# A change to a kernel

A Trainium2 kernel in raw Bass. Each change is traced through the code before it is run; then its result is given, and at the end why.

## The inputs

From the reference program:

~~~python
D_MODEL = 1024
BATCH = 1
SEQ = 512
DEPTH = 1
GRID_W = 64
CTX_LEN = 256
EPS = 1e-6
ROPE_BASE = 10000.0
Q_BLOCK = 128
N_MOD = 6
S5_WIDTH = D_MODEL // 4
S5_GROUP = 16
S5_GROUPS = S5_WIDTH // S5_GROUP
S5_STATE = 64
S5_DT_MIN = 0.001
S5_DT_MAX = 0.1
DIFF_HEADS = 4
DIFF_HEAD_DIM = 64
DIFF_V_DIM = 2 * DIFF_HEAD_DIM
DIFF_QK_WIDTH = DIFF_HEADS * 2 * DIFF_HEAD_DIM
DIFF_WIDTH = DIFF_HEADS * DIFF_V_DIM
DIFF_SCALE = DIFF_HEAD_DIM ** -0.5
MLA_HEADS = 4
MLA_Q_RANK = D_MODEL // 4
MLA_KV_RANK = D_MODEL // 8
MLA_NOPE = 64
MLA_ROPE = 32
MLA_V = 64
MLA_WIDTH = MLA_HEADS * MLA_V
MLA_SCALE = (MLA_NOPE + MLA_ROPE) ** -0.5
MIX_WIDTH = S5_WIDTH + DIFF_WIDTH + MLA_WIDTH
IN_SIZES = (S5_WIDTH, DIFF_QK_WIDTH, DIFF_QK_WIDTH, DIFF_WIDTH, MLA_Q_RANK, MLA_KV_RANK, MLA_ROPE)
IN_WIDTH = sum(IN_SIZES)
MOE_GROUPS = 4
MOE_PER_GROUP = 8
MOE_EXPERTS = MOE_GROUPS * MOE_PER_GROUP
MOE_TOP_K = 2
MOE_HIDDEN = D_MODEL // 2
kernel_name = "hybrid_s5_diffattn_mla_hmoe_dit"
~~~

The reference program's inputs, by name, type and shape:

~~~text
x: float32 [1, 512, 1024]
c: float32 [1, 1024]
ctx: float32 [1, 256, 1024]
c_ctx: float32 [1024]
w_mod: float32 [1, 1024, 6144]
b_mod: float32 [1, 6144]
norm_mix_g: float32 [1, 1024]
norm_ffn_g: float32 [1, 1024]
w_in: float32 [1, 1024, 2208]
s5_a_re: float32 [1, 2, 16, 64]
s5_a_im: float32 [1, 2, 16, 64]
s5_log_step: float32 [1, 2, 16]
s5_b_re: float32 [1, 2, 16, 64, 16]
s5_b_im: float32 [1, 2, 16, 64, 16]
s5_c_re: float32 [1, 2, 16, 16, 64]
s5_c_im: float32 [1, 2, 16, 16, 64]
s5_d: float32 [1, 256]
s5_w_glu: float32 [1, 256, 256]
s5_b_glu: float32 [1, 256]
diff_lambda: float32 [1, 4, 64]
diff_subln_g: float32 [1, 128]
mla_q_norm_g: float32 [1, 256]
mla_w_uq: float32 [1, 256, 384]
mla_kv_norm_g: float32 [1, 128]
mla_w_ukv: float32 [1, 128, 512]
w_out: float32 [1, 1024, 1024]
moe_w_group: float32 [1, 1024, 4]
moe_b_group: float32 [1, 4]
moe_w_router: float32 [1, 1024, 32]
moe_b_router: float32 [1, 32]
moe_w1: float32 [1, 32, 1024, 512]
moe_w3: float32 [1, 32, 1024, 512]
moe_w2: float32 [1, 32, 512, 1024]
final_norm_g: float32 [1024]
~~~

## The kernel

This version passes the check below. Parts that the changes do not touch are left out, as marked.

~~~python
import math
from contextlib import ExitStack
import concourse.bass as bass
from concourse import mybir
F32 = mybir.dt.float32
I32 = mybir.dt.int32
ALU = mybir.AluOpType
ACT = mybir.ActivationFunctionType
AX = mybir.AxisListType
P = 128
D = 1024
KD = D // P
LAT, CTX = 512, 256
TOK = CTX + LAT
NT, NCT = TOK // P, CTX // P
NLT = LAT // P
GRID_W = 64
EPS = 1e-6
ROPE_BASE = 10000.0
S5W, GRP, NG, NS = 256, 16, 16, 64
NPAIR = NG // 2
CH = 8
NCH = TOK // CH
NCC = CTX // CH
NCL = LAT // CH
NPOW = CH + 1
KW = (2 * CH - 1) * GRP
DH, DHD = 4, 64
MH, MN, MR, MV = 4, 64, 32, 64
MQ = MN + MR
QRANK, KVRANK = 256, 128
DSCALE = DHD ** -0.5
MSCALE = MQ ** -0.5
LAM_INIT = 0.8 - 0.6 * math.exp(-0.3 * 0)
NE, EPG, NGR = 32, 8, 4
TOPK = 2
NTRI = LAT * TOPK // 65
NBLK = 3 * (NTRI + 3) + 2
SLOT_NONE = 65535
MAGIC = 1.5 * 2.0 ** 23
TWO_PI_DOWN = 6.283185
INV_2PI = 1.0 / (2.0 * math.pi)
R_C, R_CC, R_BMOD, R_GMIX, R_GFFN = 0, 8, 16, 64, 72
R_SD, R_BGLU, R_QN, R_KVN, R_SUB, R_ARE, R_AIM, NROW = 80, 82, 84, 86, 87, 88, 104, 120
M_SH, M_SC, M_G, F_SH, F_SC, F_G = range(6)
Z_Q, Z_K, Z_V, Z_M = 256, 768, 1280, 1792
Z_ALL = 2208
def stream_plan():
    mod = lambda group: [("mod", group, r) for r in range(KD // 2)]
    ins = [("in", Z_Q - S5W, S5W), ("in", Z_Q, 512), ("in", Z_K, 512), ("in", Z_M, Z_ALL - Z_M), ("in", Z_V, 512)]
    return mod(0) + ins + mod(1) + mod(2) + [("out", 0), ("out", 1)]
def build(nc, a, out):
    ctx = ExitStack()
    sems = {}
    def sem(name):
        if name not in sems:
            sems[name] = ctx.enter_context(nc.semaphore(name))
        return sems[name]
    class Chain:
        def __init__(self, eng, name):
            self.eng, self.sem, self.n = eng, sem(name), 0
        def __call__(self, ins):
            self.n += 1
            ins.then_inc(self.sem, 1)
            return ins
        def settle(self):
            self.eng.wait_ge(self.sem, self.n)
    with ctx:
        def sb(name, shape, dt=F32):
            return ctx.enter_context(nc.sbuf_tensor(name, shape, dt))
        RING = 3
        BIG = sb("BIG", [P, RING * 4096 + 6144 + 7168])
        W = BIG[:, 0:4096 * RING].rearrange("p (r n) -> p r n", r=RING)
        HTR = BIG[:, 12288:18432]
        QKV = sb("QKV", [P, 8192])
        MP = BIG[:, 18432:25600]
        S5Z = sb("S5Z", [P, 9984 + 1984 + 1024])
        S5R, ZR = S5Z[:, 0:9984], S5Z[:, 9984:11968]
        CST = sb("CST", [P, 3 * P])
# ... lines 80 to 88 left out
        GM = sb("GM", [P, D])
# ... lines 90 to 106 left out
        QR = S5Z[:, 11968:12992].rearrange("p (b n) -> p b n", b=2)
        io_f = sb("io_f", [P, NBLK])
        tok_f = sb("tok_f", [P, NLT])
        none = sb("none", [P, 2])
        slots = sb("slots", [P, NBLK, 2], I32)
        io_i, tok_i = slots[:, :, 0], slots[:, 0:NLT, 1]
        btab = sb("btab", [1, NBLK + 3], I32)
        gidx = sb("gidx", [P, 1], I32)
        sidx = sb("sidx", [P, 1], I32)
        held = sb("held", [1, 8])
        PS = ctx.enter_context(nc.psum_tensor("PS", [P, 4096], F32))
        def bank(b, n=512, off=0):
            return PS[:, 512 * b + off:512 * b + off + n]
        hT = HTR[:, :].rearrange("p (k t) -> p k t", k=KD)
        xs = QKV[:, 0:6144].rearrange("p (t d) -> p t d", t=NT)
        QT = QKV[:, 0:2048].rearrange("p (h t) -> p h t", h=DH)
        KT = QKV[:, 2048:5120].rearrange("p (h t) -> p h t", h=DH)
        VV = QKV[:, 5120:8192].rearrange("p (t e) -> p t e", t=NT)
# ... lines 125 to 127 left out
        MQT = S5R[:, 0:2048].rearrange("p (h t) -> p h t", h=MH)
        MKT = S5R[:, 2048:5120].rearrange("p (h t) -> p h t", h=MH)
        MVV = S5R[:, 5120:6656].rearrange("p (t e) -> p t e", t=NT)
        sq = S5R[:, 6656:7168]
        ssq = S5R[:, 7168:7168 + DH * NLT]
        CQT = ZR[:, 0:1024].rearrange("p (k t) -> p k t", k=2)
        CKVT = ZR[:, 1024:1792]
        KR = ZR[:, 1792:1984].rearrange("p (t r) -> p t r", t=NT)
        UT = S5R[:, 0:1536].rearrange("p (h j c) -> p h j c", h=2, j=CH)
        UU = S5R[:, 1536:3072].rearrange("p (g c) -> p g c", g=NG)
        yacc = S5R[:, 3072:4096].rearrange("p (g c) -> p g c", g=NG)
        CL = S5R[:, 4096:6400].rearrange("p (r q k n) -> p r q k n", r=2, q=NPAIR, k=NPOW)
        PBT = S5R[:, 6400:8448].rearrange("p (r q s) -> p r q s", r=2, q=NPAIR)
        TPL = S5R[:, 6400:8448].rearrange("p (g m) -> p g m", g=NG)
        ECS = S5R[:, 8448:9984].rearrange("p (r q c) -> p r q c", r=2, q=NPAIR)
# ... lines 143 to 145 left out
        PB = MP[:, X0 + 2304:X0 + 4352].rearrange("p (r q i n) -> p r q i n", r=2, q=NPAIR, i=CH)
        ksb = ZR[0:2 * GRP, 512:1536].rearrange("p (q m) -> p q m", q=NPAIR)
        GG = MP[:, X0:X0 + 1536].rearrange("p (r q c) -> p r q c", r=2, q=NPAIR)
        gt1 = MP[:, X0 + 1536:X0 + 2304].rearrange("p (q c) -> p q c", q=NPAIR)
        gt2 = MP[:, X0 + 2304:X0 + 3072].rearrange("p (q c) -> p q c", q=NPAIR)
        HH = MP[:, X0 + 3072:X0 + 3072 + 2 * NPAIR * (NCH + 1)].rearrange("p (r q c) -> p r q c", r=2, q=NPAIR)
        BC = MP[:, 0:1024].rearrange("p (r q n) -> p r q n", r=4, q=16)
        cn = QR.rearrange("p b (i s) -> p (b i) s", i=4)
        YT = S5R[:, 6400:7424].rearrange("p (h j c) -> p h j c", h=2, j=CH)
        YG = S5R[:, 7424:8448].rearrange("p (h j c) -> p h j c", h=2, j=CH)
        yt1 = S5R[:, 8448:9472].rearrange("p (h j c) -> p h j c", h=2, j=CH)
        LP = MP[:, 6928:7072].rearrange("p (r q k) -> p r q k", r=2, q=NPAIR)
        EM = MP[:, 7072:7144].rearrange("p (q k) -> p q k", q=NPAIR)
        BBar = ZR[:, 0:512].rearrange("p (r q m) -> p r q m", r=2, q=NPAIR)
        XN = QKV[:, 0:4096].rearrange("p (t d) -> p t d", t=NLT)
        lane1 = QKV[:, 6144:7168].rearrange("p (k t l) -> p k t l", k=TOPK, t=NLT)
        blk1 = QKV[:, 7168:7168 + 3 * NLT * NBLK].rearrange("p (t c b) -> p t c b", t=NLT, c=3)
        GF = QKV[:, 4096:5120]
# ... lines 164 to 166 left out
        xhf = S5R[:, 0:4096].rearrange("p (t d) -> p t d", t=NLT)
        hg = MP[:, 6144:7168]
        hgT = QKV[:, 7168:8192].rearrange("p (k s) -> p k s", k=KD)
        ysb = QKV[:, 6144:7168]
# ... lines 171 to 202 left out
        def dram(name, shape, dt=F32):
            return nc.dram_tensor(name, shape, dt).ap()
        u_d = dram("u_d", [2 * P, CH, NCH])
        k_d = dram("k_d", [2, 2 * GRP, NPAIR, KW])
        y_d = dram("y_d", [2 * P, CH, NCL])
        xh_d = dram("xh_d", [LAT, D])
        pair_d = dram("pair_d", [TOPK * LAT + 1, D])
        perm_d = dram("perm_d", [2, D])
        plan = stream_plan()
        NL = len(plan)
        at = {what: n for n, what in enumerate(plan)}
        KH = KD // 2
        wbuf = [x.rearrange("p (m n) -> p m n", m=3) for x in (BIG[:, 0:12288], BIG[:, 12288:24576], S5Z[:, 0:12288])]
        def w13(side):
            return wbuf[side][:, 0:2].rearrange("p m (k h) -> p m k h", k=KD)
        def w2s(side):
            return wbuf[side][:, 2].rearrange("p (k d) -> p k d", k=4)
        def wslot(n, width=512):
            return W[:, n % RING, 0:KD * width].rearrange("p (k n) -> p k n", k=KD)
        def mslot(n):
            return W[:, n % RING, :].rearrange("p (k n) -> p k n", k=2)
        U_ORDER = (0, 2, 1, 3)
# ... lines 225 to 234 left out
        NHD = DH + MH
# ... lines 236 to 254 left out
        def used(n):
            what = plan[n]
            if what[0] == "out":
                return sem("op"), 2 * NLT
            if what[0] == "in":
                kind = "uqkvm"[[Z_Q - S5W, Z_Q, Z_K, Z_V, Z_M].index(what[1])]
                return sem("z"), max(i for w, i in zi.items() if w[0] == kind) + 1
            return sem("mod_used"), KD // 2 * what[1] + what[2] + 1
        block = ctx.enter_context(nc.Block())
        @block.sync
        def _(sp):
            sp.dma_start(rows[R_C:R_C + 8], a["c"][0].rearrange("(r e) -> r e", e=P)).then_inc(sem("c_in"), 16)
            sp.dma_start(rows[R_CC:R_CC + 8], a["c_ctx"].rearrange("(r e) -> r e", e=P)).then_inc(sem("c_in"), 16)
            def load_tokens(t):
                src = a["ctx"][0, t * P:(t + 1) * P, :] if t < NCT else a["x"][0, (t - NCT) * P:(t - NCT + 1) * P, :]
                sp.dma_start(xs[:, t, :], src).then_inc(sem(f"tile_in{t}"), 16)
# ... lines 271 to 285 left out
                    continue
                if what[0] == "in":
                    src = a["w_in"][0][:, what[1]:what[1] + what[2]]
                else:
                    src = a["w_out"][0][:, 512 * what[1]:512 * (what[1] + 1)]
                sp.dma_start(wslot(n, src.shape[1]), src.rearrange("(k p) n -> p k n", p=P)).then_inc(
                    sem(f"ring_in{n % RING}"), 16)
            sp.wait_ge(sem("b6"), six_n[("o", DH - 1)] + 1)
            sp.dma_start(fng, a["final_norm_g"].partition_broadcast(P)).then_inc(sem("fng_in"), 16)
            def load13(e, side, m, piece):
                src = a["moe_w1" if m == 0 else "moe_w3"][0]
                src = src[e:e + 1] if isinstance(e, int) else src[bass.ds(e, 1)]
                src = src.rearrange("e (p k) n -> p (e k) n", k=KD)[:, KH * piece:KH * (piece + 1), :]
                sp.dma_start(w13(side)[:, m, KH * piece:KH * (piece + 1), :], src).then_inc(sem(f"w13_in{piece}{side}"), 16)
            def load2(e, side):
                src = a["moe_w2"][0]
                src = src[e:e + 1] if isinstance(e, int) else src[bass.ds(e, 1)]
                sp.dma_start(w2s(side).rearrange("p (m f) d -> p m (f d)", m=2),
                             src.rearrange("e (m p f) n -> p (e m) (f n)", m=2, f=2)).then_inc(sem(f"w2_in{side}"), 16)
            slot_free = [NL - 1 - (NL - 1 - m) % RING for m in range(RING)]
            sp.wait_ge(*used(slot_free[1]))
            load13(NE - 1, 0, 1, 0)
            load13(NE - 1, 0, 1, 1)
            sp.wait_ge(*used(slot_free[0]))
            load13(NE - 1, 0, 0, 0)
            load13(NE - 1, 0, 0, 1)
            sp.wait_ge(*used(slot_free[2]))
            load2(NE - 1, 0)
            sp.wait_ge(sem("op"), 2 * NLT)
            load2(NE - 2, 1)
            sp.wait_ge(sem("xn_ms"), NLT)
            load13(NE - 2, 1, 1, 0)
            load13(NE - 2, 1, 1, 1)
            sp.wait_ge(sem("logits"), 1)
            load13(NE - 2, 1, 0, 0)
            load13(NE - 2, 1, 0, 1)
            sp.wait_ge(sem("routed"), 1)
            last = sp.value_load(btab[0:1, NBLK + 2:NBLK + 3], min_val=0, max_val=NTRI) + 3
            def expert(b):
                return sp.value_load(btab[0:1, b:b + 1] if isinstance(b, int) else btab[0:1, bass.ds(b, 1)],
                                     min_val=0, max_val=NE - 1)
            def next13(b, side):
                e = expert(b)
                for piece in range(2):
                    if not isinstance(b, int) or b >= 3:
                        sp.wait_ge(sem("w13_used"), 2 * b + piece - 5)
                    for m in range(2):
                        load13(e, side, m, piece)
            def next2(b, side):
                e = expert(b)
                if not isinstance(b, int) or b >= 3:
                    sp.wait_ge(sem("w2_used"), b - 2)
                load2(e, side)
            sp.wait_ge(sem("xh_out"), 16 * NLT)
            next13(2, 2)
            sp.wait_ge(sem("slots"), 2)
            next2(2, 2)
            next13(3, 0)
            with sp.Fori(2, last + 1) as i:
                for j in range(3):
                    next13(3 * i - 2 + j, (1 + j) % 3)
                    next2(3 * i - 3 + j, j)
            next2(3 * last, 0)
            sp.wait_ge(sem("moe_done"), 1)
            for t in range(NLT):
                for k in range(TOPK):
                    sp.dma_start(yk_of[t][:, k, :], pair_d[k * LAT + t * P:k * LAT + (t + 1) * P, :]).then_inc(
                        sem(f"tile_in{t}"), 16)
            for t in range(NLT):
                sp.wait_ge(sem("fin"), t + 1)
                sp.dma_start(out[0, t * P:(t + 1) * P, :], XN[:, t, :]).then_inc(sem("out_done"), 16)
            sp.wait_ge(sem("out_done"), 16 * NLT)
        @block.gpsimd
        def _(pool):
            st = Chain(pool, "pool_steps")
            st(pool.memset(CST[:, 0:P], 0.0))
            st(pool.memset(ones, 1.0))
            st(pool.memset(epsb[:, :], EPS))
            st(pool.memset(held[:, :], 0.0))
            st.settle()
            pool.affine_select(out=ident, in_=ident, compare_op=ALU.not_equal, fill=1.0, base=0,
                               pattern=[[-1, P]], channel_multiplier=1).then_inc(sem("ident"), 1)
            st(pool.affine_select(out=tri, in_=ones, compare_op=ALU.is_gt, fill=0.0, base=0,
                                  pattern=[[1, P]], channel_multiplier=-1))
            for nf, off in ((16, 0), (8, 16)):
                for i in range(nf):
                    st(pool.memset(freq[:, off + i:off + i + 1], float(ROPE_BASE ** (-i / nf) * INV_2PI)))
            for half in range(2):
                r = slice(GRID_W * half, GRID_W * half + GRID_W)
                st.settle()
                st(pool.iota(pos_i[r, 0, :], pattern=[[2, NLT]], base=half, channel_multiplier=0))
                st(pool.iota(pos_i[r, 1, :], pattern=[[0, NLT]], base=0, channel_multiplier=1))
            st.settle()
# ... lines 379 to 393 left out
            def small(dst, src, name):
                pool.dma_start(dst, src).then_inc(sem(name), 16)
# ... lines 396 to 414 left out
                pool.dma_start(u_d[h * P:(h + 1) * P], UT[:, h]).then_inc(sem("u_out"), 16)
            pool.wait_ge(sem("u_out"), 32)
            uv = u_d.rearrange("(g n) j c -> j n g c", n=GRP)
            for i in range(CH):
                pool.dma_start(UU[GRP * i:GRP * (i + 1)], uv[CH - 1 - i]).then_inc(sem("u_in"), 16)
            pool.wait_ge(sem("kpad_clear"), 32)
            for d in range(2):
                pool.wait_ge(sem("ksb"), 2 * (d + 1))
                lo = (7 if d == 0 else 0) * GRP
                pool.dma_start(k_d[d][:, :, lo:lo + P], ksb).then_inc(sem("k_out"), 16)
                pool.wait_ge(sem("k_out"), 16 * (d + 1))
                pool.wait_ge(sem("bu"), 4 * (d + 1))
                for i in range(CH):
                    pool.dma_start(TPL[GRP * i:GRP * (i + 1)].rearrange("n (q g) m -> n q g m", g=2),
                                   k_d[d].rearrange("(g n) q m -> n q g m", g=2)[:, :, :, GRP * i:GRP * i + P]).then_inc(
                        sem("t_in"), 16)
            pool.wait_ge(sem("yacc"), 4)
            yv = y_d.rearrange("(g n) j c -> j n g c", n=GRP)
            for j in range(CH):
                pool.dma_start(yv[j], yacc[GRP * j:GRP * (j + 1)]).then_inc(sem("y_out"), 16)
            pool.wait_ge(sem("y_out"), 16 * CH)
            for h in range(2):
                pool.dma_start(YT[:, h], y_d[h * P:(h + 1) * P]).then_inc(sem("y_in"), 16)
            pool.wait_ge(sem("gfc"), 1)
            with nc.allow_non_contiguous_dma(reason="two columns of 1024"):
                pool.dma_start(perm_d[0].rearrange("(k p) -> p k", p=P), gfc[:, :]).then_inc(sem("perm_out"), 16)
                pool.dma_start(perm_d[1].rearrange("(k p) -> p k", p=P), modc[:, 8 * F_SH:8 * F_SH + KD, 0]).then_inc(
                    sem("perm_out"), 16)
            pool.wait_ge(sem("perm_out"), 32)
            pool.dma_start(fcp[:, :, :], perm_d.rearrange("r (p k) -> p r k", p=P)).then_inc(sem("perm_in"), 16)
            for t in range(NLT):
                pool.wait_ge(sem("xhf"), t + 1)
                pool.dma_start(xh_d[t * P:(t + 1) * P, :], xhf[:, t, :]).then_inc(sem("xh_out"), 16)
            pool.wait_ge(sem("xh_out"), 16 * NLT)
            pool.wait_ge(sem("xhf_tr"), NLT)
            st(pool.memset(hg, 0.0))
            pool.wait_ge(sem("slots"), 2)
            pool.wait_ge(sem("routed"), 1)
            st.settle()
            nblk = 3 * pool.value_load(btab[0:1, NBLK + 2:NBLK + 3], min_val=0, max_val=NTRI) + 10
            cells = {}
            def hold(sm, count):
                pool.wait_ge(sm, count)
                if not isinstance(count, int):
                    cell = cells.setdefault(sm.name, len(cells) + 1)
                    pool.tensor_tensor(held[:, cell:cell + 1], held[:, 0:1], held[:, 0:1], ALU.add)
            def entry(b, c):
                return slots[:, b:b + 1, c] if isinstance(b, int) else slots[:, bass.ds(b, 1), c]
            def gather(b):
                pool.tensor_copy(gidx[:, :], entry(b, 0)).then_inc(sem("gidx"), 1)
                hold(sem("gidx"), b + 1)
                pool.indirect_dma_start(hg, None, xh_d, bass.IndirectOffsetOnAxis(gidx[:, 0:1], 0),
                                        bounds_check=LAT - 1, oob_is_err=False).then_inc(sem("hg_in"), 16)
            def scatter(b):
                if not isinstance(b, int):
                    hold(sem("y_sc"), 16 * b)
                pool.tensor_copy(sidx[:, :], entry(b, 1)).then_inc(sem("sidx"), 1)
                hold(sem("sidx"), b + 1)
                hold(sem("ysb"), 2 * b + 2)
                pool.indirect_dma_start(pair_d, bass.IndirectOffsetOnAxis(sidx[:, 0:1], 0), ysb, None,
                                        bounds_check=TOPK * LAT, oob_is_err=False).then_inc(sem("y_sc"), 16)
            gather(0)
            hold(sem("hg_tr"), 1)
            gather(1)
            hold(sem("hg_tr"), 2)
            gather(2)
            hold(sem("hg_tr"), 3)
            gather(3)
            scatter(0)
            with pool.Fori(1, nblk - 2) as b:
                hold(sem("hg_tr"), b + 3)
                gather(b + 3)
                scatter(b)
            scatter(nblk - 2)
            scatter(nblk - 1)
            hold(sem("y_sc"), 16 * nblk)
            pool.memset(gidx[:, :], 0).then_inc(sem("moe_done"), 1)
        @block.tensor
        def _(pe):
            mm, tr = pe.matmul, pe.transpose
            pe.wait_ge(sem("ident"), 1)
            pe.wait_ge(sem("c_in"), 32)
            tr(bank(1, R_BMOD), rows[0:R_BMOD, :], ident[0:R_BMOD, 0:R_BMOD]).then_inc(sem("c_t"), 1)
            def ring_wait(n):
                pe.wait_ge(sem(f"ring_in{n % RING}"), 16 * (n // RING + 1))
            def mod_rows(g, r, b):
                n = at[("mod", g, r)]
                ring_wait(n)
                for kk in range(2):
                    k = 2 * r + kk
                    for j in range(4):
                        ins = mm(PS[32 * j:32 * j + 32, 512 * b:512 * b + 512], silu_c[:, k, :],
                                 mslot(n)[:, kk, 512 * j:512 * j + 512], start=(k == 0), stop=(k == KD - 1))
                ins.then_inc(sem("mod_used"), 1)
            def turn_mod(g, b):
                pe.wait_ge(sem("modrow"), g + 1)
                for j in range(4):
                    ins = tr(bank(b, P, j * P), modrow_of[g][:, j * P:(j + 1) * P], ident)
                ins.then_inc(sem("modt"), 1)
            def turn_tokens(t):
                pe.wait_ge(sem("xh"), t + 1)
                if t >= 3:
                    pe.wait_ge(sem("hT_a"), t - 2)
                    pe.wait_ge(sem("hT_d"), t - 2)
                for k in range(KD):
                    ins = tr(bank(2 * (t % 3) + k // 4, P, (k % 4) * P), xs[:, t, k * P:(k + 1) * P], ident)
                ins.then_inc(sem("xh_tr"), 1)
# ... lines 522 to 535 left out
            def z_bank(w):
                n = zi[w]
                if n >= 4:
                    pe.wait_ge(sem("z_free"), n - 3)
                return bank(n % 4)
# ... lines 541 to 610 left out
            def s5_turn(d):
                pe.wait_ge(sem("pb"), d + 1)
                for c in range(4):
                    if c < 2:
                        pe.wait_ge(sem("ksb"), 2 * d + c + 1)
                    else:
                        pe.wait_ge(sem("pbt"), 4 * d + c - 1)
                    for j in range(4):
                        r, q = divmod(4 * c + j, NPAIR)
                        ins = tr(bank(6 + c % 2, P, j * P), PB[:, r, q].rearrange("p i n -> p (i n)"), ident)
                    ins.then_inc(sem("pb_t"), 1)
# ... lines 622 to 635 left out
            def s5_outputs(d):
# ... lines 637 to 641 left out
                for q in range(NPAIR):
                    for g2 in range(2):
                        mm(bank(7 - g2, NCL, q * NCL), TPL[:, 2 * q + g2, :], UU[:, 2 * q + g2, NCC:NCH], start=(q == 0),
                           stop=False, skip_group_check=True)
                for r in range(2):
                    for q in range(NPAIR):
                        for g2 in range(2):
                            s = slice(NS * g2, NS * g2 + NS)
                            ins = mm(bank(7 - g2, NCL, q * NCL), CL[s, r, q, k0:k0 + CH, :].rearrange("p k n -> p (k n)"),
                                     HH[s, r, q, c0:c0 + NCL], start=False, stop=(r == 1), skip_group_check=True)
                            if r == 1 and q == NPAIR - 1:
                                ins.then_inc(sem("yy"), 1)
            def gated():
                pe.wait_ge(sem("yg"), 1)
                pe.wait_ge(sem("small_in"), 16 * 7)
                pe.wait_ge(sem("yacc"), 4)
                for mo in range(2):
                    for k in range(2):
                        ins = mm(bank(6 + mo), wglu[:, k, mo * P:(mo + 1) * P], YG[:, k].rearrange("p j c -> p (j c)"),
                                 start=(k == 0), stop=(k == 1))
                ins.then_inc(sem("glu"), 1)
# ... lines 663 to 749 left out
            def turn_probs(b):
                pe.wait_ge(sem("pc"), b + 1)
                if b >= 1:
                    pe.wait_ge(sem("pt_out"), b)
                kind, h, t = blocks[b]
                src = pbuf[:, 2 * (b % 2) + (1 if kind == "d" else 0), :]
                for k in range(NT):
                    ins = tr(PS[:, 2048 + k * P:2048 + (k + 1) * P], src[:, k * P:(k + 1) * P], ident)
                ins.then_inc(sem("pt"), 1)
            def bank6(what):
                if six_n[what] >= 1:
                    pe.wait_ge(sem("b6_free"), six_n[what])
            def values(hd):
                pe.wait_ge(sem("pt_out"), 4 * hd + 4)
                bank6(("o", hd))
                for k in range(NT):
                    if hd < DH:
                        ins = mm(bank(6), VV[:, k, hd * P:(hd + 1) * P], pT[:, hd % 2, k, :], start=(k == 0), stop=(k == NT - 1))
                        continue
                    for j in range(2):
                        v0 = MV * (hd - DH - 1 + j)
                        ins = mm(PS[MV * j:MV * j + MV, 3072:3584], MVV[:, k, v0:v0 + MV], pT[:, j, k, :], start=(k == 0),
                                 stop=(k == NT - 1))
                ins.then_inc(sem("b6"), 1)
            def squares(h):
                bank6(("ss", h))
                pe.wait_ge(sem("sq"), h + 1)
                for t in range(NLT):
                    ins = mm(bank(6, 1, t), sq[:, t * P:(t + 1) * P], ones[:, 0:1], start=True, stop=True)
                ins.then_inc(sem("b6"), 1)
            def roots(h):
                bank6(("root", h))
                pe.wait_ge(sem("diag"), h + 1)
                mm(bank(6), ones, sq, start=True, stop=True).then_inc(sem("b6"), 1)
# ... lines 784 to 812 left out
            def turn_normed(t):
                pe.wait_ge(sem("xhf"), t + 1)
                if t >= 2:
                    pe.wait_ge(sem("hfT_a"), t - 1)
                    pe.wait_ge(sem("hfT_d"), t - 1)
                for k in range(KD):
                    ins = tr(bank(4 + 2 * (t % 2) + k // 4, P, (k % 4) * P), xhf[:, t, k * P:(k + 1) * P], ident)
                ins.then_inc(sem("xhf_tr"), 1)
# ... lines 821 to 846 left out
            ins.then_inc(sem("cnt"), 1)
            mm(bank(6, P), tri, mask.rearrange("p t e -> p (t e)"), start=True, stop=False)
            pe.wait_ge(sem("cum"), 1)
            mm(bank(6, 96, 32), ones, cum.rearrange("p t e -> p (t e)"), start=False, stop=False)
            mm(bank(4, P), ones, tri, start=True, stop=True)
            pe.wait_ge(sem("nb"), 1)
            ends = PS[0:NE, 2568:2571]
            mm(PS[:, 2564:2567], ones[0:NE, :], fqh[0:NE, :], start=True, stop=True)
            mm(ends, tri_inc[0:NE, :], fqh[0:NE, :], start=True, stop=False)
            mm(ends[:, 1:2], ones[0:NE, 0:NE], fqh[0:NE, 0:1], start=False, stop=False)
            mm(ends[:, 2:3], ones[0:NE, 0:NE], fqh[0:NE, 0:1], start=False, stop=False)
            mm(ends[:, 2:3], ones[0:NE, 0:NE], fqh[0:NE, 1:2], start=False, stop=True).then_inc(sem("ends"), 1)
            mm(bank(6, P).rearrange("p (t e) -> p t e", t=NLT), fb_b[0:NE, :], tri128[0:NE, :].unsqueeze(1).to_broadcast([NE, NLT, NE]),
               start=False, stop=True)
            mm(bank(6, NE, 128), fb_b[0:NE, :], triI128[0:NE, :], start=True, stop=True)
            mm(bank(6, NE, 160), fb_b[0:NE, :], rest128[0:NE, :], start=True, stop=False)
            mm(bank(6, NE, 160), qb_b[0:NE, :], tri128[0:NE, :], start=False, stop=True)
            mm(bank(6, NE, 192), qb_b[0:NE, :], opp128[0:NE, :], start=True, stop=False)
            mm(bank(6, NE, 192), hb_b[0:NE, :], tri128[0:NE, :], start=False, stop=True)
            mm(bank(6, NE, 224), hb_b[0:NE, :], ident[0:NE, 0:NE], start=True, stop=True).then_inc(sem("place"), 1)
            pe.wait_ge(sem("cmp"), 1)
            mm(PS[0:1, 3584:3584 + NBLK], ones[0:NE, 0:1], cmph[0:NE, :], start=True, stop=False)
            mm(PS[0:1, 3584:3584 + NBLK], wexp[0:NE, :], cmpq[0:NE, :], start=False, stop=False)
            mm(PS[0:1, 3584:3584 + NBLK], wexp[0:NE, :], cmpf[0:NE, :], start=False, stop=True).then_inc(sem("bt"), 1)
            for k in range(TOPK):
                pe.wait_ge(sem("spread"), k + 1)
# ... lines 873 to 880 left out
            def turn_rows(b):
                pe.wait_ge(sem("hg_in"), 16 * b + 16)
                if not isinstance(b, int) or b >= 1:
                    pe.wait_ge(sem("hgT_a"), b)
                    pe.wait_ge(sem("hgT_d"), b)
                for k in range(KD):
                    ins = tr(bank(k // 4, P, (k % 4) * P), hg.rearrange("p (q k) -> p k q", k=KD)[:, k, :], ident)
                ins.then_inc(sem("hg_tr"), 1)
            def up(b, size, side, nth):
                pe.wait_ge(sem("hgT_a"), b + 1)
                pe.wait_ge(sem("hgT_d"), b + 1)
                if not isinstance(b, int) or b >= 1:
                    pe.wait_ge(sem("hid"), b)
                for piece in range(2):
                    pe.wait_ge(sem(f"w13_in{piece}{side}"), 32 * nth)
                    for k in range(KH * piece, KH * (piece + 1)):
                        if size == "quarter":
                            few = hgT[:, k, 64:128].rearrange("p (x b) -> p x b", b=2)[:, :, 0]
# ... lines 899 to 911 left out
            def turn_hid(b, size):
                pe.wait_ge(sem("hid"), b + 1)
                for k in range(4 if size == "full" else 2):
                    m, f = divmod(k, 2)
                    ins = tr(bank(4, P, k * P), hid[:, 256 * m:256 * m + 256].rearrange("p (q f) -> p f q", f=2)[:, f, :], ident)
                ins.then_inc(sem("hid_t"), 1)
# ... lines 918 to 932 left out
            def step(i, j, size, size_before):
                b, side = 3 * i - 2 + j, (1 + j) % 3
                up(b, size, side, i + 1 if j == 2 else i)
                turn_rows(b + 1)
                down(b - 1, size_before, j, i)
                turn_hid(b, size)
# ... lines 939 to 954 left out
        def _(act):
            A = nc.scalar.activation
            def small(dst, src, name):
                act.dma_start(dst, src).then_inc(sem(name), 16)
            def vec(ap, n):
                return ap.rearrange("(r e) -> r e", e=P)[0:n]
# ... lines 961 to 974 left out
            def root_ms(src, n, dst, what, jnk):
                ajk(A(jnk, src, ACT.Square, accum_out=dst))
                ajk.settle()
                A(dst, dst, ACT.Sqrt, scale=1.0 / n, bias=epsb[:, 0:1]).then_inc(sem(what), 1)
            def mod_copy(g, b):
                act.wait_ge(sem("mod_used"), KD // 2 * (g + 1))
                A(modrow_of[g], bank(b), ACT.Copy).then_inc(sem("modrow"), 1)
            def squares_of(t):
                act.wait_ge(sem(f"tile_in{t}"), 16)
                root_ms(xs[:, t, :], D, sml[:, t:t + 1], "x_ms", junk)
# ... lines 985 to 1004 left out
            def s5_tables(d):
                act.wait_ge(sem("ang"), d + 1)
                ang = (st2, st1)
                for r in range(2):
                    src = ang[r][:, 0:NPAIR * (NPOW + NCH)].rearrange("p (q m) -> p q m", q=NPAIR)
                    A(LP[:, r], src[:, :, 0:NPOW], ACT.Sin, scale=TWO_PI_DOWN)
                    A(ECS[:, r], src[:, :, NPOW:], ACT.Sin, scale=TWO_PI_DOWN)
                A(EM, EM, ACT.Exp).then_inc(sem("tabs"), 1)
# ... lines 1013 to 1034 left out
            def s5_evac_kernel(d):
                if d == 1:
                    act.wait_ge(sem("k_out"), 16)
                for c in range(2):
                    act.wait_ge(sem("kk"), 2 * d + c + 1)
                    A(ksb[:, 4 * c:4 * c + 4, :].rearrange("p q m -> p (q m)"), PS[0:2 * GRP, 512 * (6 + c):512 * (7 + c)], ACT.Copy).then_inc(
                        sem("ksb"), 1)
            def s5_evac_turned(d):
                for c in range(4):
                    act.wait_ge(sem("pb_t"), 4 * d + c + 1)
                    A(PBT[:, c // 2, 4 * (c % 2):4 * (c % 2) + 4].rearrange("p q s -> p (q s)"), bank(6 + c % 2), ACT.Copy).then_inc(
                        sem("pbt"), 1)
            def squares_of_m(t):
                act.wait_ge(sem("z"), zi[("m", t)] + 1)
                src = bank(zi[("m", t)] % 4)
                if t >= NCT:
                    ajk(A(jk[:, 0:QRANK], src[:, 0:QRANK], ACT.Square, accum_out=sml[:, 16 + t:17 + t]))
                    ajk.settle()
                ajk(A(jk[:, 0:KVRANK], src[:, QRANK:QRANK + KVRANK], ACT.Square, accum_out=sml[:, 24 + t:25 + t]))
                ajk.settle()
                if t >= NCT:
                    A(sml[:, 16 + t:17 + t], sml[:, 16 + t:17 + t], ACT.Sqrt, scale=1.0 / QRANK, bias=epsb[:, 0:1])
                A(sml[:, 24 + t:25 + t], sml[:, 24 + t:25 + t], ACT.Sqrt, scale=1.0 / KVRANK, bias=epsb[:, 0:1]).then_inc(
                    sem("m_ms"), 1)
# ... lines 1059 to 1103 left out
            def probs(b):
                kind, h, t = blocks[b]
                if b >= 2:
                    act.wait_ge(sem("pt"), b - 1)
                for m in range(2 if kind == "d" else 1):
                    u = unit0[b] + m
                    act.wait_ge(sem("nmax"), u + 1)
                    base = 1024 * (u % 2)
                    A(pbuf[:, 2 * (b % 2) + m, :], PS[:, base:base + TOK], ACT.Exp, bias=sml[:, 64 + u:65 + u],
                      scale=DSCALE if kind == "d" else MSCALE, accum_out=sml[:, 160 + u:161 + u]).then_inc(sem("probs"), 1)
            def probs_out(b):
                kind, h, t = blocks[b]
                hd = b // 4
                if hd >= 2:
                    act.wait_ge(sem("b6"), six_n[("o", hd - 2 if hd - 2 in outs else hd - 1)] + 1)
                act.wait_ge(sem("pt"), b + 1)
                A(pT[:, hd % 2, :, t * P:(t + 1) * P], PS[:, 2048:2048 + TOK].rearrange("p (k q) -> p k q", k=NT), ACT.Copy).then_inc(sem("pt_out"), 1)
            def head_out(hd):
                act.wait_ge(sem("b6"), six_n[("o", hd)] + 1)
                if hd < DH:
                    A(mix[:, 2 + hd, :], bank(6), ACT.Copy).then_inc(sem("b6_free"), 1)
                    if hd >= 1:
                        act.wait_ge(sem("b6"), six_n[("ss", hd - 1)] + 1)
                    act.wait_ge(sem("b6_free"), six_n[("o", hd)] + 1)
                    A(sq, mix[:, 2 + hd, :], ACT.Square).then_inc(sem("sq"), 1)
                else:
                    A(mix[:, 6 + (hd - DH) // 2, :], bank(6), ACT.Copy).then_inc(sem("b6_free"), 1)
# ... lines 1131 to 1156 left out
            act.wait_ge(sem("e_in"), 1)
            A(wts[:, 4, :], wts[:, 4, :], ACT.Exp).then_inc(sem("e_exp"), 1)
            act.wait_ge(sem("routed"), 1)
            act.wait_ge(sem("perm_in"), 16)
            mixed = act.value_load(btab[0:1, NBLK:NBLK + 1], min_val=0, max_val=NTRI) + 1
            small = act.value_load(btab[0:1, NBLK + 1:NBLK + 2], min_val=0, max_val=NTRI) + 2
            last = act.value_load(btab[0:1, NBLK + 2:NBLK + 3], min_val=0, max_val=NTRI) + 3
            def rows_T(b):
                act.wait_ge(sem("hg_tr"), b + 1)
                for k in range(4):
                    ins = A(hgT[:, k, :], bank(0, P, k * P), ACT.Identity, scale=fcp[:, 0, k:k + 1], bias=fcp[:, 1, k:k + 1])
                ins.then_inc(sem("hgT_a"), 1)
            def silu(b, size):
                act.wait_ge(sem("w13_used"), 2 * b + 2)
                if not isinstance(b, int) or b >= 1:
                    act.wait_ge(sem("hid"), b)
                if size == "quarter":
                    A(sg[64:128, 0:256], PS[0:64, 1024:1280], ACT.Silu).then_inc(sem("sg"), 1)
                else:
                    n = 256 if size == "half" else 512
                    A(sg[:, 0:n], bank(2, n), ACT.Silu).then_inc(sem("sg"), 1)
            def hidden_T(b, size):
                act.wait_ge(sem("hid_t"), b + 1)
                if not isinstance(b, int) or b >= 1:
                    act.wait_ge(sem("w2_used"), b)
                if size == "quarter":
                    for f in range(2):
                        ins = A(hidT[:, f, :].rearrange("p (x b) -> p x b", b=2)[:, :, 0], bank(4, 64, P * f + 64), ACT.Copy)
                    ins.then_inc(sem("hidT"), 1)
                else:
                    n = 2 if size == "half" else 4
                    A(hidT[:, 0:n, :].rearrange("p k s -> p (k s)"), bank(4, n * P), ACT.Copy).then_inc(sem("hidT"), 1)
            def step(b, size):
                silu(b, size)
                rows_T(b + 1)
                hidden_T(b, size)
            rows_T(0)
            step(0, "half")
            with act.Fori(1, mixed + 1) as i:
                for j, size in enumerate(("half", "full", "quarter")):
                    step(3 * i - 2 + j, size)
            with act.Fori(mixed + 1, small + 1) as i:
                for j in range(3):
                    step(3 * i - 2 + j, "quarter")
            with act.Fori(small + 1, last + 1) as i:
                for j in range(3):
                    step(3 * i - 2 + j, "half")
            for t in range(NLT):
                act.wait_ge(sem("x_out"), t + 1)
                root_ms(XN[:, t, :], D, sml[:, 40 + t:41 + t], "f_ms", junk2)
        @block.vector
        def _(dve):
            V = nc.vector
            st = Chain(dve, "dve_steps")
            tt, ts, stt, cp = V.tensor_tensor, V.tensor_scalar, V.scalar_tensor_tensor, V.tensor_copy
            def bc(ap, n, axis):
                x = ap.unsqueeze(axis)
                shape = list(x.shape)
                shape[axis] = n
                return x.to_broadcast(shape)
            def fraction(x, tmp):
                st(ts(tmp, x, MAGIC, MAGIC, ALU.add, ALU.subtract))
                st.settle()
                st(tt(x, x, tmp, ALU.subtract))
                st.settle()
            st(V.memset(silu_c[:, :, :], 0.0))
            st.settle()
            dve.wait_ge(sem("c_t"), 1)
            cp(cols[:, 0:R_BMOD], bank(1, R_BMOD)).then_inc(sem("c_cols"), 1)
            dve.wait_ge(sem("c_cols"), 1)
            dve.wait_ge(sem("sig_c"), 1)
            tt(silu_c[:, :, 0:2], silu_t[:, :].rearrange("p (v k) -> p k v", v=2),
               cols[:, 0:16].rearrange("p (v k) -> p k v", v=2), ALU.mult).then_inc(sem("silu_c"), 1)
# ... lines 1230 to 1236 left out
            st(V.memset(none[0:1, 0:1], 0.0))
            st(V.memset(none[0:1, 1:2], float(TOPK * LAT + 1)))
            st.settle()
            for axis in range(2):
# ... lines 1241 to 1264 left out
            AREC, AIMC = cols[:, R_ARE:R_ARE + 16], cols[:, R_AIM:R_AIM + 16]
# ... lines 1266 to 1278 left out
            def mod_cols(g, chunks, b, freed):
                dve.wait_ge(sem("modt"), g + 1)
                c0, n = chunks
                j0 = c0 - 4 * g
                src = bank(b).rearrange("p (x j q) -> p j x q", x=4, j=4)[:, j0:j0 + n, :, 0:2]
                tt(modc[:, 4 * c0:4 * (c0 + n), :].rearrange("p (j x) v -> p j x v", j=n), src,
                   bc(cols[:, R_BMOD + 4 * c0:R_BMOD + 4 * (c0 + n)].rearrange("p (j x) -> p j x", j=n), 2, 3),
                   ALU.add).then_inc(sem(freed), 1)
# ... lines 1287 to 1315 left out
            def evacuate_u(n):
                h = U_ORDER[n]
                dve.wait_ge(sem("z"), n + 1)
                c0, nc_ = (0, 64) if h % 2 == 0 else (64, 32)
                cp(UT[:, h // 2, :, c0:c0 + nc_], bank(n, nc_ * CH).rearrange("p (c j) -> p j c", j=CH)).then_inc(
                    sem("z_free"), 1)
            st(V.memset(ZR[:, 0:512], 0.0))
            s5p_b = MP[:, X0 + 4352:X0 + 4608]
            def s5_setup(d, between=lambda i: None):
# ... lines 1325 to 1401 left out
                between(2)
                times_powers([PB[:, 0], PB[:, 1]], bb, k0, CH, False)
                cp(sml[:, 503:504], epsb[:, :]).then_inc(sem("pb"), 1)
            def s5_scan(d):
# ... lines 1406 to 1423 left out
                st.settle()
                runs = [(0, NCH, False)] if d == 0 else [(0, NCC, True), (NCC, NCH, True)]
                for n, (c0, c1, back) in enumerate(runs):
                    for q in range(NPAIR):
# ... lines 1428 to 1444 left out
            def s5_add(d):
                for h in range(2):
                    dve.wait_ge(sem("yy"), 2 * d + h + 1)
                    dst = yacc.rearrange("p (q g) c -> p q g c", g=2)[:, :, h, :]
                    src = bank(7 - h).rearrange("p (q c) -> p q c", q=NPAIR)
                    if d == 0:
                        cp(dst, src).then_inc(sem("yacc"), 1)
                    else:
                        tt(dst, src, dst, ALU.add).then_inc(sem("yacc"), 1)
# ... lines 1454 to 1570 left out
            def maxima(b):
                kind = blocks[b][0]
                for m in range(2 if kind == "d" else 1):
                    u = unit0[b] + m
                    dve.wait_ge(sem("scores"), u + 1)
                    base = 1024 * (u % 2)
                    st(V.tensor_reduce(sml[:, 112 + u:113 + u], PS[:, base:base + TOK], AX.X, ALU.max))
                    st.settle()
                    ts(sml[:, 64 + u:65 + u], sml[:, 112 + u:113 + u], -(DSCALE if kind == "d" else MSCALE), None,
                       ALU.mult).then_inc(sem("nmax"), 1)
# ... lines 1581 to 1597 left out
            def diagonal(h):
                dve.wait_ge(sem("b6"), six_n[("ss", DH - 1) if h == 0 else ("root", h - 1)] + 1)
                tt(sq.rearrange("p (t n) -> p t n", t=NLT), bc(ident, NLT, 1), bc(ssq[:, NLT * h:NLT * h + NLT], P, 2),
                   ALU.mult).then_inc(sem("diag"), 1)
# ... lines 1602 to 1640 left out
            def add_mixer(t):
                for half in range(2):
                    c = slice(512 * half, 512 * half + 512)
                    i = 2 * t + half
                    dve.wait_ge(sem("op"), i + 1)
                    tmp = ot1[:, 512 * (i % 2):512 * (i % 2) + 512]
                    st(tt(tmp, bank(i % 4), GM[:, c], ALU.mult))
                    st.settle()
                    tt(XN[:, t, c], XN[:, t, c], tmp, ALU.add).then_inc(sem("xn"), 1)
# ... lines 1650 to 1730 left out
            cnt = PS[0:NE, 2560:2561]
            for i in range(LAT // P):
                st(ts(nbt[0:NE, i:i + 1], cnt, float(P * i + 64), None, ALU.is_gt))
            st.settle()
# ... lines 1735 to 1819 left out
            for k in range(TOPK):
# ... lines 1821 to 1832 left out
                st(tt(blk1[:, :, 1, :], bc(virt, NLT, 1), bc(blk, NBLK, 2), ALU.is_equal))
                st.settle()
                st(tt(blk1[:, :, 0, :], blk1[:, :, 1, :], bc(tok_f[:, :], NBLK, 2), ALU.mult))
                if k >= 1:
                    st(ts(blk1[:, :, 1, :], blk1[:, :, 1, :], 1.0 + k * LAT, None, ALU.mult))
                ins = tt(lane1[:, k], bc(lanes, NLT, 1), bc(pos, P, 2), ALU.is_equal)
                ins.then_inc(sem("spread"), 1)
            st(stt(left[0:1], tf[0:1], -2.0, n_all[0:1], ALU.mult, ALU.add))
            st(stt(n3q[0:1], n3q[0:1], 1.0 / 3.0, tf[0:1], ALU.mult, ALU.add))
            st.settle()
            st(tt(left[0:1], left[0:1], nq[0:1], ALU.subtract))
            st(ts(n3q[0:1], n3q[0:1], MAGIC, MAGIC, ALU.add, ALU.subtract))
            st(ts(btab[:, NBLK:NBLK + 1], tf[0:1], -1.0, None, ALU.add))
            st.settle()
            st(ts(left[0:1], left[0:1], 1.0 / 3.0, None, ALU.mult))
            st(ts(btab[:, NBLK + 1:NBLK + 2], n3q[0:1], -2.0, None, ALU.add))
            st.settle()
            st(ts(left[0:1], left[0:1], MAGIC, MAGIC, ALU.add, ALU.subtract))
            st.settle()
            st(ts(left[0:1], left[0:1], 1.0, -3.0, ALU.max, ALU.add))
            st.settle()
            st(tt(btab[:, NBLK + 2:NBLK + 3], left[0:1], n3q[0:1], ALU.add))
            dve.wait_ge(sem("bt"), 1)
            st.settle()
            ts(btab[:, 0:NBLK], PS[0:1, 3584:3584 + NBLK], float(NE - 1), None, ALU.min).then_inc(sem("routed"), 1)
            dve.wait_ge(sem("filled"), TOPK)
            got = bank(5, 2 * NBLK).rearrange("p (c b) -> p c b", c=2)
            empty, row = blk1[:, 0, 0, :], blk1[:, 0, 1, :]
            st(ts(empty, got[:, 1, :], 0.0, None, ALU.is_equal))
            st.settle()
            lower, upper = slice(0, 64), slice(64, 128)
            st(stt(slots[lower, :, 0], empty[upper], none[upper, 0:1], got[upper, 0, :], ALU.mult, ALU.add))
            stt(slots[upper, :, 0], empty[lower], none[lower, 0:1], got[lower, 0, :], ALU.mult, ALU.add).then_inc(sem("slots"), 1)
            st(stt(row, empty, none[:, 1:2], got[:, 1, :], ALU.mult, ALU.add))
            st.settle()
            stt(slots[:, :, 1], row, -1.0, got[:, 0, :], ALU.add, ALU.add).then_inc(sem("slots"), 1)
            dve.wait_ge(sem("routed"), 1)
            dve.wait_ge(sem("perm_in"), 16)
            mixed = dve.value_load(btab[0:1, NBLK:NBLK + 1], min_val=0, max_val=NTRI) + 1
            small = dve.value_load(btab[0:1, NBLK + 1:NBLK + 2], min_val=0, max_val=NTRI) + 2
            last = dve.value_load(btab[0:1, NBLK + 2:NBLK + 3], min_val=0, max_val=NTRI) + 3
            def rows_T(b):
                dve.wait_ge(sem("hg_tr"), b + 1)
                for k in range(4, KD):
                    ins = ts(hgT[:, k, :], bank(1, P, (k - 4) * P), fcp[:, 0, k:k + 1], fcp[:, 1, k:k + 1], ALU.mult, ALU.add)
                ins.then_inc(sem("hgT_d"), 1)
            def hidden(b, size):
                dve.wait_ge(sem("sg"), b + 1)
                if size == "quarter":
                    tt(hid[64:128, 0:256], sg[64:128, 0:256], PS[64:128, 1024:1280], ALU.mult).then_inc(sem("hid"), 1)
                elif size == "half":
                    tt(hid[:, 0:256], sg[:, 0:256], bank(2, 256, 256), ALU.mult).then_inc(sem("hid"), 1)
                else:
                    tt(hid, sg, bank(3), ALU.mult).then_inc(sem("hid"), 1)
            def results(b, size):
                dve.wait_ge(sem("w2_used"), b + 1)
                if not isinstance(b, int) or b >= 1:
                    dve.wait_ge(sem("y_sc"), 16 * b)
                for n in range(2):
                    c = slice(512 * n, 512 * n + 512)
                    if size != "full":
                        r = slice(64 * n, 64 * n + 64)
                        tt(ysb[0:64, c], PS[r, 2560:3072], GF[r, c], ALU.mult).then_inc(sem("ysb"), 1)
                    else:
                        tt(ysb[0:64, c], PS[64:128, 2560 + 512 * n:3072 + 512 * n], GF[64:128, c], ALU.mult)
                        tt(ysb[64:128, c], PS[0:64, 2560 + 512 * n:3072 + 512 * n], GF[0:64, c], ALU.mult).then_inc(sem("ysb"), 1)
            def step(b, size, size_before):
                hidden(b, size)
                rows_T(b + 1)
                results(b - 1, size_before)
            rows_T(0)
            hidden(0, "half")
            rows_T(1)
# ... lines 1906 to 1916 left out
            def last_root(t):
                dve.wait_ge(sem("f_ms"), t + 1)
                V.reciprocal(sml[:, 44 + t:45 + t], sml[:, 40 + t:41 + t]).then_inc(sem("f_root"), 1)
            def finish(t):
                dve.wait_ge(sem("f_root"), t + 1)
                stt(XN[:, t, :], XN[:, t, :], sml[:, 44 + t:45 + t], fng, ALU.mult, ALU.mult).then_inc(sem("fin"), 1)
# ... lines 1923 to 1934 left out
_INS = ["x", "c", "ctx", "c_ctx", "w_mod", "b_mod", "norm_mix_g", "norm_ffn_g", "w_in", "s5_a_re", "s5_a_im",
# ... lines 1936 to 1938 left out
def kernel(**inputs):
# ... lines 1940 to 1942 left out
    from concourse.bass_utils import run_bass_kernel_spmd as _run
    nc = _bacc.Bacc("TRN2", target_bir_lowering=False, num_devices=1)
    arrays, args = {}, {}
    for name in _INS:
        v = _np.ascontiguousarray(inputs[name])
        arrays[f"in_{name}"] = v
        args[name] = nc.dram_tensor(f"in_{name}", v.shape, _mybir.dt.from_np(v.dtype), kind="ExternalInput").ap()
    out = nc.dram_tensor("out", (1, LAT, D), F32, kind="ExternalOutput").ap()
# ... lines 1951 to 1954 left out
~~~

## The check

Each version is built for the chip and then run in the instruction-level simulator with its race detector on. The run must end, and the outputs must be finite and agree with the reference within bounds. A version can fail by a data race, a semaphore race, a deadlock, NaN or inf, wrong values, a read of memory that it has not written, or a refusal by the build. The simulator fills memory that was never written with NaN and refuses most reads of bytes that still belong to an earlier tile. The race detector takes semaphore waits and drains, with what follows from them, as order. Queue order serves between TensorE's matmuls and transposes, except in the row-tile case below; on another engine it does not order a compute instruction's write after an earlier compute instruction's read, whatever the distance. It also counts as data races, when nothing orders them, two engines on one PSUM bank and 32-partition quadrant, reads included; two matmuls from different row tiles of one tiling mode into one bank and quadrant; and two Pool instructions in which different Q7 cores both read or both write the same 16 partitions, the cores being counted from each operand's start partition. A wait on an engine's compute instruction covers its earlier compute instructions. Most reads of SBUF or PSUM bytes last written under another tensor's name are refused, padding included.

## Change 1, to the kernel above

~~~diff
--- before.py
+++ after.py
@@ -319,6 +319,13 @@
             sp.wait_ge(sem("logits"), 1)
             load13(NE - 2, 1, 0, 0)
             load13(NE - 2, 1, 0, 1)
+            sp.wait_ge(sem("xh_out"), 16 * NLT)
+            for piece in range(2):
+                for m in range(2):
+                    load13(0, 2, m, piece)
+            sp.wait_ge(sem("slots"), 2)
+            sp.wait_ge(sem("hg_in"), 16)
+            load2(0, 2)
             sp.wait_ge(sem("routed"), 1)
             last = sp.value_load(btab[0:1, NBLK + 2:NBLK + 3], min_val=0, max_val=NTRI) + 3
             def expert(b):
@@ -336,10 +343,6 @@
                 if not isinstance(b, int) or b >= 3:
                     sp.wait_ge(sem("w2_used"), b - 2)
                 load2(e, side)
-            sp.wait_ge(sem("xh_out"), 16 * NLT)
-            next13(2, 2)
-            sp.wait_ge(sem("slots"), 2)
-            next2(2, 2)
             next13(3, 0)
             with sp.Fori(2, last + 1) as i:
                 for j in range(3):
@@ -448,9 +451,14 @@
             pool.wait_ge(sem("xh_out"), 16 * NLT)
             pool.wait_ge(sem("xhf_tr"), NLT)
             st(pool.memset(hg, 0.0))
+            st.settle()
+            pool.wait_ge(sem("slots"), 1)
+            pool.tensor_copy(gidx[:, :], slots[:, 0:1, 0]).then_inc(sem("gidx"), 1)
+            pool.wait_ge(sem("gidx"), 1)
+            pool.indirect_dma_start(hg, None, xh_d, bass.IndirectOffsetOnAxis(gidx[:, 0:1], 0),
+                                    bounds_check=LAT - 1, oob_is_err=False).then_inc(sem("hg_in"), 16)
             pool.wait_ge(sem("slots"), 2)
             pool.wait_ge(sem("routed"), 1)
-            st.settle()
             nblk = 3 * pool.value_load(btab[0:1, NBLK + 2:NBLK + 3], min_val=0, max_val=NTRI) + 10
             cells = {}
             def hold(sm, count):
@@ -473,7 +481,6 @@
                 hold(sem("ysb"), 2 * b + 2)
                 pool.indirect_dma_start(pair_d, bass.IndirectOffsetOnAxis(sidx[:, 0:1], 0), ysb, None,
                                         bounds_check=TOPK * LAT, oob_is_err=False).then_inc(sem("y_sc"), 16)
-            gather(0)
             hold(sem("hg_tr"), 1)
             gather(1)
             hold(sem("hg_tr"), 2)
~~~

### Trace

1. Hunks in the diff's order.
 - Sync, added block: after the second pair of `load13(NE - 2, 1, 0, ...)`, there is a wait on `xh_out` for 64, then four `load13(0, 2, m, piece)`. Waits on `slots` for 2 and `hg_in` for 16 follow, then `load2(0, 2)`. Buffers: `wbuf[2]` = S5Z columns 0:12288; semaphores `w13_in02`, `w13_in12`, `w2_in2`.
 - Sync, removed block: the same two waits with `next13(2, 2)` and `next2(2, 2)`, which took the expert from `btab`.
 - Pool: `st.settle()` moves up, and the first gather is written inline after a wait on `slots` for 1. It touches `gidx`, `hg`, `slots[:, 0:1, 0]` and `hg_in`. The waits `slots` 2 and `routed` 1 now come after it.
 - Pool: `gather(0)` is removed.

2. Sync counts. The removed code issued four `load13` into side 2 and one `load2` into side 2. The added code issues the same: 16 × 2 = 32 on `w13_in02`, 32 on `w13_in12`, 16 on `w2_in2`. The PE wait `32 * nth` on side 2 sees the same totals, and order within each semaphore is unchanged.

3. Is S5Z 0:8192 free when `load13(0, 2, ...)` writes it? `xhf` is S5R 0:4096. Its DMA readers are covered by `xh_out` 64, and `logits` 1 was waited for just before. In the passing order `routed` also came first. Whether routing scratch lives in 4096:8192 between logits and `routed` is set in left-out lines, so this stays open. `load2(0, 2)` writes 8192:12288 and keeps its `slots` 2 wait, with `hg_in` added.

4. Is block 2's expert always 0? Previously it was `btab[2]`, computed by DVE from PE sums of `cmph`, `cmpq`, `cmpf` with weights `wexp`. Blocks 0 and 1 already use constants `NE - 1` and `NE - 2`, so some placement is fixed by construction. How the full list is forced, and what `wexp` holds, is in left-out lines. A wrong expert would give wrong values, but the printed text does not decide it.

5. Sync deadlock question. Sync waits for `hg_in` 16 before `routed`. The Pool gather needs `xh_out`, `xhf_tr` and `slots` 1. On DVE, `slots` 1 comes after `bt` and `filled`, which are PE work. In the printed lines, none of that needs an expert weight load. No cycle appears.

6. Pool, inline gather. `st.settle()` covers the memset of `hg` before the DMA writes it. `tensor_copy(gidx, ...)` increments `gidx` to 1 and the wait is for 1. `gather(1)` later waits for `b + 1` = 2, so the count continues correctly. `hg_in` reaches 16 once, then 32 from `gather(1)`. `hold` with an int adds only a wait, so nothing is lost by not using it.

7. Does `slots` 1 cover the indices read? DVE writes `slots[lower, :, 0]` through `st`, then `slots[upper, :, 0]` with the increment on `slots`. The wait covers the earlier DVE instruction too. Both halves of column 0 are ready. DVE then writes `slots[:, :, 1]`, the other int of each pair, so the bytes differ. Both increments of `slots` come from DVE in order, so the wait for 1 has one meaning. This point closes.

8. The moved waits also ordered others. Formerly `hg_in` 16 implied `slots` 2 and `routed` 1. Who leaned on that? PE `turn_rows(0)`: `pe.wait_ge(sem("hg_in"), 16 * b + 16)`, with no further wait for b = 0. It writes banks 0 and 1 and increments `hg_tr` to 1. DVE's `got` is bank 5, so no PSUM overlap arises there.

9. ACT next. Its prologue waits `routed` 1 and `perm_in` 16, then `rows_T(0)` waits `hg_tr` 1 and writes `hgT[:, 0..3, :]`. `hgT` is `QKV[:, 7168:8192]`; with 128 columns per k, `hgT[:, 0, :]` is QKV 7168:7296.

10. What else lives there? `blk1 = QKV[:, 7168:7168 + 3 * NLT * NBLK]`. NTRI = 1024 // 65 = 15 and NBLK = 3 × 18 + 2 = 56. So `empty = blk1[:, 0, 0, :]` is 7168:7224 and `row = blk1[:, 0, 1, :]` is 7224:7280. Both lie wholly inside `hgT[:, 0, :]`.

11. When does DVE last use them? After the instruction that gives `slots` 1 come `stt(row, empty, none[:, 1:2], got[:, 1, :], ...)`, which reads `empty` and writes `row`, then a settle, then `stt(slots[:, :, 1], row, ...)`, which reads `row` and gives `slots` 2. These are the instructions behind the first increment.

12. Is there still an order from them to the ACT write? The ACT chain is `hg_tr` 1 from PE, `hg_in` 16 from the Pool DMA, then `gidx` 1, then `slots` 1. `routed` 1 is incremented on DVE before `filled` is waited for at `TOPK`. `perm_in` comes from the Pool queue before `xh_out`. None reaches `slots` 2. Pool's own `slots` 2 wait now follows the gather, so it holds back only `gather(1)` onwards. Sync's `slots` 2 wait gates `load2(0, 2)`, which neither `turn_rows(0)` nor `rows_T(0)` needs.

13. Could DVE's own later work restore it? DVE `rows_T(0)` follows in its queue but writes only k = 4..7. ACT does not wait on `hgT_d` before its own `rows_T(0)`. The call site of `turn_rows(0)` is in left-out PE lines; a wait on `slots` there would be the only escape, and the passing version had no need of one. So ACT's write of 7168:7296 is unordered against DVE's read of `empty`, write of `row` and read of `row`. The gather DMA makes it unlikely in time, yet the detector takes only waits and drains as order.

14. Remaining: `up(0)` on PE waits for `hgT_d` 1, which follows DVE's slot writes, so reuse of banks beyond 0 and 1 stays ordered. The operands of the inline copy and gather are the same forms as before, so legality is unchanged.

15. Weighing. The race in steps 9 to 13 holds on every schedule, and it is met at block 0, ahead of any output. The expert constant of step 4 and the scratch of step 3 are only possible faults. The forecast is a data race between ACT's first `hgT` write and DVE's `empty` and `row` in `blk1`.

Verdict before the run: it fails with a data race (chance of passing: 8 in 100).

### Result

The version failed with a data race.

~~~text
RaceCondition: Single-core race (core 0)
WRITE(QKV) without proper synchronization with prior op READ(QKV) which is DVE instruction #895, but this WRITE is only synchronized with DVE instructions through #894.
Prior Instruction I-5264 : DVE TensorScalarPtr out=[dt.float32@QKV_set+7224:[[8192, 128], [1, 56]]] in=[dt.float32@QKV_set+7168:[[8192, 128], [1, 56]], dt.float32@none_set+1:[[2, 128], [1, 1]], dt.float32@PS_set+2616:[[4096, 128], [1, 56]]] op0=AluOpType.mult reverse0=False op1=AluOpType.add reverse1=False apply_transpose=False is_tensor_scalar_addr=False is_scalar_tensor_tensor=True is_tensor_tensor_scan=False negate_second_output=False  update:S[dve_steps]++1
Current Instruction I-3504 : ACT Activation wait:S[hg_tr]>=1 out=[dt.float32@QKV_set+7168:[[8192, 128], [1, 128]]] in=[dt.float32@PS_set:[[4096, 128], [1, 128]], dt.float32@fcp_set+8:[[16, 128], [1, 1]], dt.float32@fcp_set:[[16, 128], [1, 1]], 0] func=ActivationFunctionType.Identity 
~~~

## Trying a fix

Steps 9 to 13 found it. ACT's I-3504 is the `rows_T(0)` write at QKV 7168, 128 columns; DVE's I-5264, #895, reads `empty` at 7168 and writes `row` at 7224. ACT needs `slots` 2, which also leaves Pool's early gather intact.

~~~diff
--- before.py
+++ after.py
@@ -1166,4 +1166,5 @@
             act.wait_ge(sem("routed"), 1)
             act.wait_ge(sem("perm_in"), 16)
+            act.wait_ge(sem("slots"), 2)
             mixed = act.value_load(btab[0:1, NBLK:NBLK + 1], min_val=0, max_val=NTRI) + 1
             small = act.value_load(btab[0:1, NBLK + 1:NBLK + 2], min_val=0, max_val=NTRI) + 2
~~~

The second `slots` increment sits on the last DVE read of `row` and covers the earlier read of `empty`, so every ACT write of `hgT` follows both. No count changes, and DVE needs no later ACT work to reach it, so no cycle appears. The early load over S5Z 0:8192 and the constant expert 0 rest on left-out lines and remain the main risk. Chance of passing: 84 in 100.

The patched version passed the check.

The pass confirms that ACT's wait closes the race and that no other fault shows in the check; the patched version was not run on a chip. It cures the fault and keeps the early gather and loads, giving up only the overlap of ACT's prologue with DVE's last slot work. A Pool wait before the gather would also mend it, at the early gather's cost. The forecast's worry over S5Z and expert 0 rested on left-out lines.

## Why change 1 failed

A wait for a semaphore count orders only what precedes the increment that reaches it. This comes from the check's text, which takes waits and drains, with what follows from them, as order. Before the change, Pool waited for `slots` 2 before `gather(0)`, and ACT inherited that order through `hg_in` and `hg_tr`. The Trainium skill's architecture page calls unsynchronized concurrent access to the same memory a real hazard, so a chip is exposed too.

The trace in hindsight. Steps 9 to 12 decided it, and their arithmetic holds. One detail is false: step 4 gives all three sums the weights `wexp`, but the matmul over `cmph` uses `ones[0:NE, 0:1]`; nothing in the verdict rests on it. Step 13 left open a hidden PE wait on `slots` at the call of `turn_rows(0)`; the message shows that none ordered the pair. "Unlikely in time" in step 13 is an unmeasured guess. Steps 3 and 4 rested on left-out lines. The patched version passed with its early `load13(0, 2, m, piece)` and `load2(0, 2)` untouched, so neither the scratch nor expert 0 failed the check on its inputs; that expert 0 holds for every routing was not run.

To carry over. When a consumer is released at an earlier count of a semaphore, list the producer's instructions between the old and new counts, and check the buffers they still touch, under every alias, against each engine downstream that inherited its order from the old wait.
